# A change to a kernel

A Trainium2 kernel in raw Bass. Each change is traced through the code before it is run; then its result is given, and at the end why.

## The inputs

From the reference program:

~~~python
D_MODEL = 1024
BATCH = 1
SEQ = 128
DEPTH = 1
DEC_BATCH = 1
DEC_SEQ = 256
PAST_LEN = 128
GRID_W = 64
EPS = 1e-6
GLA_HEADS = 4
GLA_DK = 64
GLA_DV = 128
GLA_GATE_RANK = 16
GLA_GATE_NORM = 16.0
GLA_CHUNK = 32
GLA_KEY_W = GLA_HEADS * GLA_DK
GLA_VAL_W = GLA_HEADS * GLA_DV
MLA_HEADS = 4
Q_LORA = 256
KV_LORA = 128
NOPE_DIM = 64
ROPE_DIM = 32
V_DIM = 128
QK_DIM = NOPE_DIM + ROPE_DIM
MLA_OUT_W = MLA_HEADS * V_DIM
ROPE_THETA = 10000.0
ATTN_BLOCK = 128
MIX_W = GLA_VAL_W + MLA_OUT_W
IN_WIDTHS = (GLA_KEY_W, GLA_KEY_W, GLA_VAL_W, GLA_VAL_W, GLA_GATE_RANK, GLA_GATE_RANK, Q_LORA, KV_LORA, ROPE_DIM)
D_IN = sum(IN_WIDTHS)
N_EXPERTS = 64
TOP_K = 8
N_GROUPS = 8
TOPK_GROUPS = 4
D_EXPERT = 256
ROUTED_SCALE = 2.5
MOE_BLOCK = 128
kernel_name = 'hybrid_gla_mla_moe_diffusion_step'
~~~

The reference program's inputs, by name, type and shape:

~~~text
x_prompt: float32 [1, 128, 1024]
x_sample: float32 [1, 256, 1024]
c: float32 [1, 1024]
state_gla_fwd: float32 [1, 1, 4, 64, 128]
state_gla_bwd: float32 [1, 1, 4, 64, 128]
cache_mla_ckv: float32 [1, 1, 128, 128]
cache_mla_krope: float32 [1, 1, 128, 32]
c_ctx: float32 [1024]
w_ada: float32 [1, 1024, 6144]
b_ada: float32 [1, 6144]
g_norm1: float32 [1, 1024]
g_norm2: float32 [1, 1024]
w_in: float32 [1, 1024, 1984]
w_gk_fwd: float32 [1, 16, 256]
b_gk_fwd: float32 [1, 256]
w_gk_bwd: float32 [1, 16, 256]
b_gk_bwd: float32 [1, 256]
g_gla_out: float32 [1, 128]
g_q_lora: float32 [1, 256]
w_uq: float32 [1, 256, 384]
g_kv_lora: float32 [1, 128]
w_ukv: float32 [1, 128, 768]
g_qk_q: float32 [1, 96]
g_qk_k: float32 [1, 96]
w_out: float32 [1, 1024, 1024]
w_router: float32 [1, 1024, 64]
b_router: float32 [1, 64]
w_exp_gate: float32 [1, 64, 1024, 256]
w_exp_up: float32 [1, 64, 1024, 256]
w_exp_down: float32 [1, 64, 256, 1024]
w_sh_gate: float32 [1, 1024, 256]
w_sh_up: float32 [1, 1024, 256]
w_sh_down: float32 [1, 256, 1024]
~~~

## The kernel

This version passes the check below. Parts that the changes do not touch are left out, as marked.

~~~python
from contextlib import ExitStack
import numpy as np
import concourse.bass as bass
from concourse import mybir
F32 = mybir.dt.float32
F32R = mybir.dt.float32r
BF16 = mybir.dt.bfloat16
I32 = mybir.dt.int32
ALU = mybir.AluOpType
ACT = mybir.ActivationFunctionType
AX = mybir.AxisListType
P = 128
D = 1024
NC = D // P
NT = 3
TOK = NT * P
EPS = 1e-6
GH, GDK, GDV = 4, 64, 128
MH, NOPE, ROPE, VD = 4, 64, 32, 128
# ... lines 20 to 40 left out
def shape_constants():
    i = np.arange(P)
    ident = np.eye(P, dtype=np.float32)
    before = (i[:, None] <= i[None, :]).astype(np.float32)
    after = (i[:, None] >= i[None, :]).astype(np.float32)
# ... lines 46 to 66 left out
    first = quarter < np.where(wide, 3, 2)
    ranks = np.where(first, unit - 1, FREE - unit)
    ranks[0] = np.where(first[0], FREE, FREE + 1)
# ... lines 70 to 95 left out
for _n, _w in (("g_gla_out", GDV), ("g_q_lora", QL), ("g_kv_lora", KL), ("g_qk_q", QK), ("g_qk_k", QK), ("b_router", NE)):
# ... lines 97 to 101 left out
def rows_pc(w, n):
    return w.rearrange("(p c) n -> p c n", c=NC)
def build(nc, A, O):
    ctx = ExitStack()
    with ctx:
        base = (nc.sbuf_base + 63) // 64 * 64
        def at(name, off, shape, dt=F32):
            return nc.alloc_sbuf_tensor_at(name, shape, dt, offset=base + int(off * KB))
        def sem(name):
            return ctx.enter_context(nc.semaphore(name))
        keep = at("keep", 0, [P, KEEP_W])
        small = at("small", 2.5, [P, 600])
        x_sb = at("x_sb", 10, [P, NT, D])
        prob = at("prob", 10, [P, MH, TOK])
        cqT = at("cqT", 16, [P, 2, TOK])
# ... lines 117 to 124 stand in the diff
        val = at("val", 50.875, [P, 4, MH, VD])
        key = at("key", 58.875, [P, 4, MH, QK])
        qry = at("qry", 64.875, [P, NT, MH, QK])
        keyT = at("keyT", 69.375, [QK, MH, 4 * P])
        qryT = at("qryT", 77.375, [QK, MH, TOK])
        tconst = at("tconst", 83.375, [P, CONST_W - KEEP_W - LATE_W])
        rows = at("rows", 87.25, [P, ROW_W])
        krope = at("krope", 90.25, [P, 4, ROPE])
        ckvn = at("ckvn", 90.75, [P, 4, KL])
# ... lines 134 to 137 left out
        w_g = at("w_g", 140, [P, NC, 512])
        w_out = at("w_out", 124, [P, NC, D])
# ... lines 140 to 144 left out
        state0 = at("state0", 118, [P, 2, 2, GDV])
        state1 = at("state1", 120, [P, 4, 2, GDV])
        ada1 = at("ada1", 156, [P, NC, 2, 512])
        ada2 = [at("ada2a", 156, [P, 2 * D]), at("ada2b", 179, [P, 2 * D])]
        w_uq = at("w_uq", 164, [P, 2, MH * QK])
        w_ukv = at("w_ukv", 167, [P, MH * (NOPE + VD)])
        modrow = at("modrow", 171, [P, 2, 512])
        g2m = at("g2m", 175, [P, 512])
        v_sb = at("v_sb", 187, [P, NT, GH * GDV])
        g_sb = at("g_sb", 193, [P, NT, GH * GDV])
        qkT = at("qkT", 199, [P, 4, TOK])
        stateP = at("stateP", 199, [P, 2, 2, GH, GDV])
# ... lines 157 to 163 stand in the diff
        for n, (_, w) in CW.items():
            if n not in KEEP + LATE:
                TCW[n] = (o, w)
                o += w
        def tc(n):
            return tconst[:, TCW[n][0]:TCW[n][0] + TCW[n][1]]
        def row(n):
            return rows[:, RW[n][0]:RW[n][0] + RW[n][1]]
        small_used = [0]
# ... lines 173 to 196 left out
        ss2, v2, r2, t2 = sm(2, NT), sm(2, NT), sm(2, NT), sm(2, NT)
        ssk, vk, rk, tk = sm(4, MH), sm(4, MH), sm(4, MH), sm(4, MH)
        ssq, vq, rq, tq = sm(NT, MH), sm(NT, MH), sm(NT, MH), sm(NT, MH)
        sso, vo, ro, to = sm(NT, MH), sm(NT, MH), sm(NT, MH), sm(NT, MH)
        nmax, psum_p, rden = sm(NT, MH), sm(NT, MH), sm(NT, MH)
        gsm = sm(3, 12)
        gex = sm(3, 12)
        gtot = sm(2, NT)
        gqs = at("gqs", 9.0, [P, QK])
        ps = ctx.enter_context(nc.psum_tensor("ps", [P, 8, 512], F32))
        names = ("consts_in x_in cols_in w_mla_in w_qk_in w_v_in w_g_in w_u_in cache_in state_in brow_in bank0_zero modrow_zero "
                 "w_out_in silu_ready mod1_sb modT_done xn_ready h_ready xT_done xT_sb proj_done proj_sb "
# ... lines 209 to 221 stand in the diff
        sq3 = at("sq3", 186, [P, D])
        h2 = at("h2", 34, [P, NT, D])
        h2T = at("h2T", 62, [P, NC, TOK])
        xg = at("xg", 10, [P, 2, D])
        slot_row = at("slot_row", 9, [P, 2], I32)
        w_shgu = at("w_shgu", 94, [P, 2, NC, DE])
        w_shd = at("w_shd", 174, [P, 2, D])
        sh_sil = at("sh_sil", 61, [P, DE])
        sh_a = [at(f"sh_a{t}", 58 + t, [P, DE]) for t in range(NT)]
        sh_aT = [at(f"sh_aT{t}", (201, 202, 123)[t], [P, 2, P]) for t in range(NT)]
        acc = at("acc", 34, [P, NT, D])
# ... lines 233 to 239 left out
        raw_dn = [[at(f"raw_dn{k}{j}", ((110, 156), (164, 26))[k][j], [P, 2, D]) for j in range(2)] for k in range(2)]
        yhigh = at("yhigh", 124, [P, 2, D], F32R)
        ylow = at("ylow", 132, [P, 2, D], F32R)
        xs = at("xs", 62, [P, NC, PAIR])
        ys = at("ys", 70, [P, 2, D], F32R)
        yscaled = at("yscaled", 70, [P, 2, D])
# ... lines 246 to 258 left out
        gt2 = at("gt2", 18, [P, 2, D])
        h2_dram = nc.dram_tensor("h2_spill", [TOK, D], F32, kind="Internal").ap()
        mod_dram = nc.dram_tensor("mod_spill", [4, 2, D], F32, kind="Internal").ap()
# ... lines 262 to 295 left out
        names2 = ("x1_in w_router_in shgu_in shd_in late_in x1_ready sq_done h2_ready "
# ... lines 297 to 299 left out
                 "turned ast_ready y_done yh_done yl_done scat_done acc_done").split()
# ... lines 301 to 308 left out
                + [f"keyT{h}" for h in range(MH)] + [f"qryT{h}" for h in range(MH)]
                + ["A00", "A01", "kendT0", "kendT1", "U0", "U1", "p0T", "o0"] + [f"p1T{h}" for h in range(MH)]
                + ["A10", "A11", "pv0", "pv1", "o1", "mT00", "mT01"] + [f"p2T{h}" for h in range(MH)]
                + ["A20", "A21", "pv2", "mT10", "mT11", "o2", "mT20", "mT21"]
                + ["pos", "key", "tabR", "tabP", "tabG", "tabJ", "tabK", "start"])
        misc_no = {n: k for k, n in enumerate(misc)}
        act_misc = ("kendT0", "kendT1", "U0", "U1", "p0T")
        freed_no, freed_all = {}, 0
        for n in misc:
# ... lines 318 to 324 stand in the diff
        hr = [f"{n}{t}{x}" for t in range(NT) for n, x in (("h", 0), ("h", 1), ("r", ""))] \
            + [f"sa{t}" for t in range(NT)]
        hr_no = {n: k for k, n in enumerate(hr)}
        NADA = 16
        def mbank(n, w=512):
            return ps[:, 5 + misc_no[n] % 3, 0:w]
        def pbank(n, w=512):
            return ps[:, proj_no[n] % 4, 0:w]
        def wbank(n):
# ... lines 334 to 348 left out
        def _(sp):
            def load(dst, src, s, n=16):
                sp.dma_start(dst, src).then_inc(S[s], n)
            load(keep[:, 0:P], A["c_keep"][:, 0:P], "consts_in")
            load(x_sb[:, 0, :], A["x_prompt"][0], "x_in")
            load(x_sb[:, 1:3, :], A["x_sample"][0].rearrange("(t p) d -> p t d", p=P), "x_in")
            load(cols[:, 0:44], A["c_cols"], "cols_in")
            w_ada = rows_pc(A["w_ada"][0], 6 * D)
            w_in = A["w_in"][0].rearrange("(c p) n -> p c n", p=P)
            low, high = slice(0, NC // 2), slice(NC // 2, NC)
            for h in range(2):
                for c in range(NC):
                    if h:
                        sp.wait_ge(S["ada1_used"], c + 1)
                    cols_ = w_ada[:, c, 0:2 * D].rearrange("p (j n) -> p j n", j=2)[:, :, h * 512:(h + 1) * 512]
                    sp.dma_start(ada1[:, c], cols_).then_inc(ada1_in[c], 16)
                if not h:
                    load(w_mla[:, low], w_in[:, low, 1536:1984], "w_mla_in")
            load(w_qk[:, low], w_in[:, low, 0:512], "w_qk_in")
            load(w_mla[:, high], w_in[:, high, 1536:1984], "w_mla2_in")
            load(w_qk[:, high], w_in[:, high, 0:512], "w_qk2_in")
            load(tconst[:], A["c_trunk"], "consts_in")
            load(keep[:, P:], A["c_keep"][:, P:], "consts_in")
            load(rows[:], A["c_rows"].partition_broadcast(P), "consts_in")
            load(wgk[:], A["c_wgk"], "consts_in")
            load(krope[:, 3, :], A["cache_mla_krope"][0, 0], "cache_in")
            load(ckvn[:, 3, :], A["cache_mla_ckv"][0, 0], "cache_in")
            load(w_v[:], w_in[:, :, 512:1024], "w_v_in")
            load(w_g[:], w_in[:, :, 1024:1536], "w_g_in")
            sp.wait_ge(S["ada1_used"], 2 * NC)
            load(w_uq[:], A["w_uq"][0].rearrange("(p c) n -> p c n", c=2), "w_u_in")
            load(w_ukv[:], A["w_ukv"][0], "w_u_in")
            bias = A["b_ada"][0:1, 2 * D:].rearrange("a (j n m) -> a j n m", n=4, m=512)
            sp.wait_ge(S["modrow_zero"], 1)
            for n in range(4):
                load(modrow[32 * n:32 * n + 2], bias[:, :, n].partition_broadcast(2), "brow_in")
            for n in range(2):
                load(g2m[32 * n:32 * n + 2], A["g_norm2"][0:1, n * 512:(n + 1) * 512].partition_broadcast(2), "brow_in")
            for k in range(NADA):
                j, c = k // NC, k % NC
# ... lines 389 to 394 stand in the diff
                    load(state0[:, 1], A["state_gla_bwd"][0, 0].rearrange("(b h) k v -> (h k) b v", h=2), "state_in")
# ... lines 396 to 408 stand in the diff
            for s in range(2):
                load(gt1[:, s], mod_dram[0, s:s + 1].partition_broadcast(P), "gt1_in")
            for s in range(2):
                load(add2[:, s], mod_dram[1, s:s + 1].partition_broadcast(P), "nm_in")
                load(mul2[s][:], mod_dram[2, s:s + 1].partition_broadcast(P), "nm_in")
            sp.wait_ge(S["misc_act"], 4)
            for d, name in ((0, "new_fwd"), (1, "new_bwd")):
                sp.dma_start(O[name][0, 0].rearrange("(b h) k v -> (h k) b v", h=2), state1[:, d]).then_inc(S["out_done"], 16)
            sp.wait_ge(S["misc_done"], misc_no["pv2"] + 1)
            sp.dma_start(x1[:, 1:3, :], A["x_sample"][0].rearrange("(t p) d -> p t d", p=P)).then_inc(S["x1_in"], 16)
            sp.wait_ge(S["misc_done"], misc_no["o2"] + 1)
            sp.wait_ge(S["out_done"], 64)
            sp.dma_start(w_router[:], rows_pc(A["w_router"][0], NE)).then_inc(S["w_router_in"], 16)
# ... lines 422 to 427 left out
            def gate_up_of(e):
                return A["c_gate_up"][e].rearrange("p (c n) -> p c n", c=NC)
            def down_of(e):
                return A["w_exp_down"][0, e].rearrange("(p c) n -> p c n", c=2)
# ... lines 432 to 434 left out
            sp.dma_start(w_shgu[:, 0], rows_pc(A["w_sh_gate"][0], DE)).then_inc(S["shgu_in"], 16)
            sp.dma_start(w_shgu[:, 1], rows_pc(A["w_sh_up"][0], DE)).then_inc(S["shgu_in"], 16)
            sp.dma_start(late[:], A["c_late"]).then_inc(S["late_in"], 16)
# ... lines 438 to 448 left out
            sp.dma_start(w_shd[:], A["w_sh_down"][0].rearrange("(p c) n -> p c n", c=2)).then_inc(S["shd_in"], 16)
# ... lines 450 to 484 left out
        def _(pe):
            def mm(out, l, r, first, last):
                return nc.tensor.matmul(out, l, r, start=first, stop=last)
# ... lines 488 to 495 left out
            def open_proj(n):
                k = proj_no[n]
                if k >= 4:
                    pe.wait_ge(S["proj_sb"], k - 3)
                return pbank(n)
            ada_next = [0]
            def ada(n=1):
                for _ in range(n):
                    k = ada_next[0]
                    if k >= NADA:
                        return
                    j, c = k // NC, k % NC
                    pe.wait_ge(ada2_in[k % 2], 16 * (k // 2 + 1))
                    if j and c == 0:
                        pe.wait_ge(S["ada2_sb"], j)
                    for n in range(4):
                        last = mm(ps[32 * n:32 * n + 2, 4, :], silu_c[:, c, :], ada2[k % 2][:, n * 512:(n + 1) * 512], c == 0, c == NC - 1)
                    last.then_inc(S["ada2_done"], 1)
                    ada_next[0] += 1
# ... lines 515 to 531 left out
            def token_rows(n, t, w, cs=range(NC)):
                o = (open_proj(n) if cs[0] == 0 else pbank(n))[:, 0:w.shape[2]]
                for c in cs:
                    if n == "mla0":
                        pe.wait_ge(S["h_ready"], c + 1)
                    last = mm(o, hT[:, c, t * P:(t + 1) * P], w[:, c, :], c == 0, c == NC - 1)
                if cs[-1] == NC - 1:
                    last.then_inc(S["proj_done"], 1)
            def qk_rows(k, cs=range(NC)):
                if cs[0] == 0 and k:
                    pe.wait_ge(S["lr_sb"], NT)
# ... lines 543 to 545 left out
                if cs[-1] == NC - 1:
                    last.then_inc(S["proj_done"], 1)
# ... lines 548 to 566 left out
            first, second = range(NC // 2), range(NC // 2, NC)
            pe.wait_ge(S["mod1_sb"], 1)
            token_rows("mla0", 0, w_mla, first)
# ... lines 570 to 572 left out
            token_rows("mla1", 1, w_mla, first)
            for c in range(3, 6):
                ada1_piece(1, c)
            token_rows("mla2", 2, w_mla, first)
# ... lines 577 to 581 left out
            qk_rows(0, first)
            pe.wait_ge(S["w_mla2_in"], 16)
            for t in range(NT):
                token_rows(f"mla{t}", t, w_mla, second)
            pe.wait_ge(S["w_qk2_in"], 16)
            for k in range(4):
                qk_rows(k, second if k == 0 else range(NC))
                if k == 0:
                    pe.wait_ge(S["lr_sb"], NT)
# ... lines 591 to 594 left out
                if k > 1:
                    ada()
                if k == 1:
# ... lines 598 to 614 left out
                    ada()
            pe.wait_ge(S["w_v_in"], 16)
            token_rows("v0", 0, w_v)
            ada(2)
# ... lines 619 to 623 left out
                    mm(o[:, 0:384], ckvnT[:, t * P:(t + 1) * P], w_ukv[:, n * 384:(n + 1) * 384], True, True)\
                        .then_inc(S["misc_done"], 1)
            pe.wait_ge(S["misc_sb"], freed_no["cqT1"])
            for t in range(NT):
                o = open_misc(f"qm{t}")
                for c in range(2):
                    last = mm(o[:, 0:MH * QK], cqT[:, c, t * P:(t + 1) * P], w_uq[:, c, :], c == 0, c == 1)
                last.then_inc(S["misc_done"], 1)
            ada()
            for t in (1, 2):
# ... lines 634 to 642 stand in the diff
                for t in range(4):
                    last = nc.tensor.transpose(o[0:QK, t * P:(t + 1) * P], key[:, t, h, :], ident)
                last.then_inc(S["misc_done"], 1)
            pe.wait_ge(S["qry_ready"], 1)
            for h in range(MH):
                o = open_misc(f"qryT{h}")
                for t in range(NT):
# ... lines 650 to 664 stand in the diff
                o = [open_misc(f"A{t}{par}") for par in range(2)]
                last = [None, None]
                for hh in range(2):
                    for d in range(2):
                        for par in range(2):
                            r = slice(par * GDK, (par + 1) * GDK)
                            last[par] = mm(o[par][:, (hh * 2 + d) * P:(hh * 2 + d + 1) * P],
                                           decay_m[r, d * 2 + hh, t * P:(t + 1) * P],
                                           decay_p[r, d * 2 + hh, t * P:(t + 1) * P], True, True)
                for par in range(2):
                    last[par].then_inc(S["misc_done"], 1)
            def gla_out(t):
                pe.wait_ge(S["attn_ready"], t + 1)
# ... lines 678 to 680 left out
                for h in range(GH):
                    oh = o[:, h * GDV:(h + 1) * GDV]
                    last = mm(oh, attn[:, h % 2, h // 2, 0, :], v_sb[:, t, h * GDV:(h + 1) * GDV], True, not t)
# ... lines 684 to 689 left out
                    o = open_misc(f"p{t}T{h}")
                    pe.wait_ge(S["prob_ready"], 4 + (t - 1) * MH + h + 1)
                    for k in range(NT):
                        last = nc.tensor.transpose(o[:, k * P:(k + 1) * P], prob[:, h, k * P:(k + 1) * P], ident)
                    last.then_inc(S["misc_done"], 1)
            def prob_v(t):
                pe.wait_ge(S["misc_sb"], freed_no[f"p{t}T3"])
                o = open_misc(f"pv{t}")
                for h in range(MH):
# ... lines 699 to 705 stand in the diff
            for n in range(2):
                o = open_misc(f"kendT{n}")
# ... lines 708 to 713 stand in the diff
                o = open_misc(f"U{n}")
                for m in range(2):
                    k = 2 * n + m
                    for h in range(GH):
                        r = h % 2 * GDK
                        last = mm(o[r:r + GDK, (m * 2 + h // 2) * GDV:(m * 2 + h // 2 + 1) * GDV],
                                  kendT[:, k, h // 2, r:r + GDK], v_sb[:, combos[k][1], h * GDV:(h + 1) * GDV], True, True)
                last.then_inc(S["misc_done"], 1)
            pe.wait_ge(S["prob_ready"], 4)
            o = open_misc("p0T")
            for h in range(MH):
# ... lines 725 to 730 stand in the diff
            o = open_misc("pv0")
            for h in range(MH):
                last = mm(o[:, h * VD:(h + 1) * VD], prob0T[:, h, :], val[:, 0, h, :], True, True)
            last.then_inc(S["misc_done"], 1)
            def mixed_t(t):
                pe.wait_ge(S["mix_done"], t + 1)
                for n in range(2):
                    o = open_misc(f"mT{t}{n}")
                    for c in range(4):
                        last = nc.tensor.transpose(o[:, c * P:(c + 1) * P], mixed[:, t, 4 * n + c::NC], ident)
                    last.then_inc(S["misc_done"], 1)
            def out_half(t, n, cs=range(NC)):
                k = wo_no[f"wo{t}{n}"]
                if cs[0] == 0:
                    pe.wait_ge(S["misc_sb"], freed_no[f"mT{t}1"])
                    if k == 0:
                        pe.wait_ge(S["ada2_sb"], 2)
                    elif k < 3:
                        pe.wait_ge(S["proj_sb"], proj_no["s21"] + 1)
                    else:
# ... lines 751 to 756 stand in the diff
            def open_hr(n):
                k = hr_no[n]
                if k < 2:
                    pe.wait_ge(S["proj_sb"], len(proj))
                else:
                    pe.wait_ge(S["hr_sb"], k - 1)
                return hbank(n)
            def h2_t(t):
                pe.wait_ge(S["h2_ready"], t + 1)
# ... lines 766 to 804 left out
            scores(2)
            gla_out(1)
            mixed_t(0)
            pe.wait_ge(S["w_out_in"], 16)
# ... lines 809 to 832 left out
            def gate_slots(first, bank=3):
                for k in range(first == 0, 2) if isinstance(first, int) else range(2):
                    for t in range(NT):
                        g = gmov[:, t, first + k, :] if isinstance(first, int) else gmov[:, t, bass.ds(first + k, 1), :].rearrange("p a b -> p (a b)")
# ... lines 837 to 879 left out
            mm(o[0:NE, 0:1], strict[0:NE, 0:NE], ntile[0:NE], True, True).then_inc(S["misc_done"], 1)
# ... lines 881 to 902 left out
            def tokens_t(half, n, first=False):
                bank = 2 if first and n else 4 + 2 * half + n
# ... lines 905 to 1058 left out
        def _(act):
# ... lines 1060 to 1070 left out
            def take(n, out, w=512, rowsn=P, scale=None):
                act.wait_ge(S["proj_done"], proj_no[n] + 1)
                i = pbank(n, w)[0:rowsn]
                if scale is None:
                    nc.scalar.copy(out, i).then_inc(S["proj_sb"], 1)
                else:
                    nc.scalar.mul(out, i, scale).then_inc(S["proj_sb"], 1)
            nc.scalar.preload_act_table_set("natural_log_exp_and_others")
# ... lines 1079 to 1081 left out
            for t in range(NT):
                i = nc.scalar.activation(sq[:, 0:D], x_sb[:, t, :], ACT.Square, accum_out=ss1[:, t:t + 1])
# ... lines 1084 to 1089 left out
            for t in range(NT):
                act.wait_ge(S["proj_done"], proj_no[f"mla{t}"] + 1)
                nc.scalar.copy(lrM[:, t], pbank(f"mla{t}")[:, 0:32].unsqueeze(1).to_broadcast([P, 4, 32])).then_inc(S["lr_sb"], 1)
                nc.scalar.copy(mla[:, t, :], pbank(f"mla{t}")[:, 32:448]).then_inc(S["proj_sb"], 1)
            act.wait_ge(S["proj_sb"], NT)
# ... lines 1095 to 1098 left out
            root(v2, t2, r2)
            for k in range(2):
                take(f"qk{k}", qkT[:, k, :], TOK, P, GDK ** -0.5)
# ... lines 1102 to 1104 left out
            nc.scalar.activation(decay_p[:], decay_p[:], ACT.Ln, bias=1.0).then_inc(S["gate_l"], 1)
            for k in range(2, 4):
                take(f"qk{k}", qkT[:, k, :], TOK)
            act.wait_ge(S["gate_d"], 1)
            nc.scalar.activation(gex, gsm, ACT.Exp, scale=1.0 / GATE_NORM).then_inc(S["decay_ready"], 1)
            nc.scalar.activation(decay_p[:], decay_m[:], ACT.Exp, scale=1.0 / GATE_NORM).then_inc(S["decay_ready"], 1)
            act.wait_ge(S["decay_ready"], 2)
            nc.scalar.activation(decay_m[:], decay_m[:], ACT.Exp, scale=-1.0 / GATE_NORM).then_inc(S["decay_ready"], 1)
            take("v0", v_sb[:, 0, :])
            root(vk, tk, rk)
# ... lines 1115 to 1121 stand in the diff
            act.wait_ge(S["max_ready"], 1)
            for h in range(MH):
                i = nc.scalar.activation(prob0[:, h, :], pbank("s0")[:, h * P:(h + 1) * P], ACT.Exp,
                                         bias=nmax[:, 0, h:h + 1], accum_out=psum_p[:, 0, h:h + 1])
                i.then_inc(S["prob_ready"], 1)
            act.wait_ge(S["prob_ready"], MH)
            act.sem_inc(S["proj_sb"], 1)
            def gla_copy(n, out):
                act.wait_ge(S["misc_done"], misc_no[n] + 1)
                nc.scalar.copy(out, mbank(n)).then_inc(S["misc_act"], 1)
            for t in (1, 2):
                if t == 2:
                    act.wait_ge(S["misc_done"], misc_no["p1T3"] + 1)
                for h in range(MH):
                    if t == 1 and h == 3:
                        for n in range(2):
                            gla_copy(f"kendT{n}", kendT[:, 2 * n:2 * n + 2].rearrange("p k b j -> p (k b j)"))
                    act.wait_ge(S["max_ready"], 1 + (t - 1) * MH + h + 1)
                    nc.scalar.activation(prob[:, h, :], pbank(f"s{t}{h}", TOK), ACT.Exp,
                                         bias=nmax[:, t, h:h + 1], accum_out=psum_p[:, t, h:h + 1])\
                        .then_inc(S["prob_ready"], 1)
                    act.wait_ge(S["prob_ready"], MH + (t - 1) * MH + h + 1)
                    act.sem_inc(S["proj_sb"], 1)
                if t == 1:
# ... lines 1146 to 1152 stand in the diff
                    act.wait_ge(S["x1_half"], 1)
                    nc.scalar.activation(sq3[:, 0:512], x1[:, t, 0:512], ACT.Square, accum_out=ssa).then_inc(S["sq_half"], 1)
                h = slice(512 if t == 2 else 0, D)
                act.wait_ge(S["x1_ready"], t + 1)
                nc.scalar.activation(sq3[:, h], x1[:, t, h], ACT.Square, accum_out=ss3[:, t:t + 1]).then_inc(S["sq_done"], 1)
                act.wait_ge(S["sq_done"], t + 1)
                root(v3[:, t:t + 1], t3[:, t:t + 1], r3[:, t:t + 1])
            def h2_take(t):
                for n in range(1 if t == 2 else 2):
# ... lines 1162 to 1169 left out
            def shared_silu(t):
# ... lines 1171 to 1173 left out
                nc.scalar.activation(sh_sil[:], wbank(f"sg{t}")[:, 0:DE], ACT.Silu).then_inc(S["sh_sil_ready"], 1)
# ... lines 1175 to 1194 left out
            def silu(p, half):
# ... lines 1196 to 1198 left out
                nc.scalar.activation(sil[:], ps[:, 0, 0:DE], ACT.Silu).then_inc(S["silu_done"], 1)
# ... lines 1200 to 1253 left out
        def _(dve):
# ... lines 1255 to 1268 left out
            def take(n):
                dve.wait_ge(S["misc_done"], misc_no[n] + 1)
                return mbank(n)
            def freed(i):
                i.then_inc(S["misc_sb"], 1)
            def mod_rows(j):
                dve.wait_ge(S["ada2_done"], NC * (j + 1))
                dve.wait_ge(S["brow_in"], 16 * 6)
                m = modrow[0:98, j]
                last = V.tensor_tensor(m, m, ps[0:98, 4, :], ALU.add)
                if j:
                    own(last)
                    for n in range(2):
                        m = modrow[32 * n:32 * n + 2, 1]
                        last = V.scalar_tensor_tensor(m, m, 1.0, g2m[32 * n:32 * n + 2], ALU.add, ALU.mult)
                        own(last) if not n else None
                last.then_inc(S["ada2_sb"], 1)
# ... lines 1286 to 1292 left out
            V.tensor_scalar(v1, ss1, 1.0 / D, EPS, ALU.mult, ALU.add).then_inc(S["rn_in"], 1)
# ... lines 1294 to 1317 left out
            own(V.tensor_scalar(v2[:, 0, :], ss2[:, 0, :], 1.0 / QL, EPS, ALU.mult, ALU.add))
            V.tensor_scalar(v2[:, 1, :], ss2[:, 1, :], 1.0 / KL, EPS, ALU.mult, ALU.add).then_inc(S["rn_in"], 1)
            dve.wait_ge(S["rn_in"], 2)
            i = take("lrT")
            freed(V.tensor_copy(lrT[:], i[:, 0:TOK]))
            root(v2, t2, r2)
# ... lines 1324 to 1332 left out
            dve.wait_ge(S["proj_done"], proj_no["mla2"] + 1)
            for k in range(4):
                i = take(f"z{k}")
                freed(V.tensor_scalar(decay_m[:, k, :], i[:, 0:TOK], gkcol[:, k:k + 1], None, ALU.add))
            i = take("ckvT")
            freed(V.tensor_copy(ckvnT[:], i))
            for c in range(2):
                i = take(f"cqT{c}")
# ... lines 1341 to 1358 left out
            V.tensor_tensor(gsm[:, 1, 0:6].unsqueeze(2), seg_p[:, 0:6, P - 1:P], seg_p[:, 0:6, mid:mid + 1], ALU.subtract)
            V.tensor_scalar(gsm[:, 1, 6:12].unsqueeze(2), seg_p[:, 6:12, mid:mid + 1], -1.0, None, ALU.mult)
            V.tensor_tensor(seg_m, seg_p, seg_p[:, :, mid:mid + 1].to_broadcast([P, 12, P]), ALU.subtract)\
                .then_inc(S["gate_d"], 1)
            for t in range(4):
                for n in range(2):
                    i = take(f"kv{t}{n}")[:, 0:384].rearrange("p (h w) -> p h w", w=NOPE + VD)
                    V.tensor_copy(key[:, t, 2 * n:2 * n + 2, 0:NOPE], i[:, :, 0:NOPE])
                    freed(V.tensor_copy(val[:, t, 2 * n:2 * n + 2, :], i[:, :, NOPE:]))
# ... lines 1368 to 1374 stand in the diff
                V.tensor_tensor(decay_p[:, 2 * d:2 * d + 2, :], decay_p[:, 2 * d:2 * d + 2, :], qkT[:, 0:2, :], ALU.mult)
                last = V.tensor_tensor(decay_m[:, 2 * d:2 * d + 2, :], decay_m[:, 2 * d:2 * d + 2, :], qkT[:, 2:4, :], ALU.mult)
            last.then_inc(S["qe_ready"], 1)
            def qk_norm(z, n, ss, v, t, r, gain, first):
                w = z[:].rearrange("p t h w -> p (t h) w")
                q = sq2[:, 0:n * MH * QK].rearrange("p (a w) -> p a w", w=QK)
# ... lines 1381 to 1386 stand in the diff
                for k in range(2):
                    rot = z[:, 1 + k, :, NOPE:]
                    c = tc("cos")[:, k * ROPE:(k + 1) * ROPE].unsqueeze(1).to_broadcast([P, MH, ROPE])
                    s = tc("sin")[:, k * ROPE:(k + 1) * ROPE].rearrange("p (a b i) -> p a b i", a=2, b=2)
                    a = sq2[:, 0:MH * ROPE].rearrange("p (h w) -> p h w", h=MH)
                    b = sq2[:, MH * ROPE:2 * MH * ROPE].rearrange("p (h w) -> p h w", h=MH)
                    b4 = b.rearrange("p h (a b i) -> p h a b i", a=2, b=2)
                    r4 = rot.rearrange("p h (a b i) -> p h a b i", a=2, b=2)
                    V.tensor_tensor(a, rot, c, ALU.mult)
# ... lines 1396 to 1405 left out
            for h in range(MH):
                i = take(f"keyT{h}")
                freed(V.tensor_copy(keyT[:, h, :], i[0:QK, :]))
            for h in range(MH):
                i = take(f"qryT{h}")
# ... lines 1411 to 1417 left out
            def g(kind, d, b, t):
                k = d * 6 + b * 3 + t
                return gex[:, kind, k:k + 1]
            dve.wait_ge(S["state_in"], 32)
            dve.wait_ge(S["zero_ready"], 1)
            for d in range(2):
                near = 1 if d == 0 else 2
                for b in range(2):
                    for hh in range(2):
# ... lines 1427 to 1433 stand in the diff
            def maxima(t, heads=range(MH)):
                for h in heads:
                    dve.wait_ge(S["proj_done"], proj_no[f"s{t}{h}"] + 1)
                    V.tensor_reduce(nmax[:, t, h:h + 1], pbank(f"s{t}{h}", TOK), AX.X, ALU.max, negate=True)\
                        .then_inc(S["max_ready"], 1)
            def gla_masks(t):
                if t:
                    dve.wait_ge(S["misc_done"], misc_no[f"o{t - 1}"] + 1)
                m = tc("before")[:, 0:1]
                for par in range(2):
                    i = take(f"A{t}{par}").rearrange("p (a d j) -> p a d j", a=2, d=2)
                    masks = tconst[:, TCW["before"][0]:TCW["before"][0] + 2 * P].rearrange("p (d j) -> p d j", d=2)
                    freed(V.tensor_tensor(attn[:, par], i, masks.unsqueeze(1).to_broadcast([P, 2, 2, P]), ALU.mult))
            def gla_take(t):
                i = take(f"o{t}")
                freed(V.tensor_copy(mixed[:, t, 0:512], i))
# ... lines 1450 to 1455 stand in the diff
            def pv_take(t):
                dve.wait_ge(S["prob_ready"], MH + t * MH)
                own(V.reciprocal(rden[:, t, :], psum_p[:, t, :]))
                i = take(f"pv{t}").rearrange("p (h w) -> p h w", h=MH)
                freed(V.tensor_tensor(mixed[:, t, 512:].rearrange("p (h w) -> p h w", h=MH), i,
                                      rden[:, t, :].unsqueeze(2).to_broadcast([P, MH, VD]), ALU.mult))
            def mix_a(t):
                dve.wait_ge(S["misc_sb"], freed_no[f"o{t}"])
                own(V.tensor_tensor(osq[:], mixed[:, t, 0:512], mixed[:, t, 0:512], ALU.mult))
                own(V.tensor_reduce(sso[:, t, :], osq[:].rearrange("p (h w) -> p h w", h=GH), AX.X, ALU.add))
                V.tensor_scalar(vo[:, t], sso[:, t], 1.0 / GDV, EPS, ALU.mult, ALU.add).then_inc(S["rn_in"], 1)
            def mix_b(t):
                root(vo[:, t], to[:, t], ro[:, t])
                dve.wait_ge(S["mix_ready"], t + 1)
                dve.wait_ge(S["misc_sb"], freed_no[f"pv{t}"])
                og = mixed[:, t, 0:512].rearrange("p (h w) -> p h w", h=GH)
                own(V.tensor_tensor(og, og, ro[:, t, :].unsqueeze(2).to_broadcast([P, GH, GDV]), ALU.mult))
                V.tensor_tensor(mixed[:, t, 0:512], mixed[:, t, 0:512], g_sb[:, t, :], ALU.mult).then_inc(S["mix_done"], 1)
            def mixed_take(t):
# ... lines 1475 to 1482 stand in the diff
            def far_state(d):
                near, far = (1, 2) if d == 0 else (2, 1)
                for b in range(2):
                    own(V.scalar_tensor_tensor(state1[:, 2 + d, b, :], state0[:, d, b, :], g(2, d, b, near), state1[:, 2 + d, b, :],
                                               ALU.mult, ALU.add))
                    for hh in range(2):
                        r = slice(hh * GDK, (hh + 1) * GDK)
                        last = V.tensor_scalar(stateP[r, far - 1, d, 2 * b + hh, :], state1[r, 2 + d, b, :], g(0, d, b, far)[r], None, ALU.mult)
                last.then_inc(S["smp_ready"], 1)
# ... lines 1492 to 1498 left out
            maxima(2, range(2))
            gla_take(1)
            mixed_take(0)
            maxima(2, range(2, MH))
# ... lines 1503 to 1510 left out
            def residual(t, ns=range(2)):
                s = min(t, 1)
                for n in ns:
# ... lines 1514 to 1525 left out
                    if t == 2:
                        V.tensor_tensor(h2[:, t, h], x1[:, t, h], mul2[s][:, h], ALU.mult).then_inc(S["xm_ready"], 1)
            def norm2(t):
                s = min(t, 1)
                r = r3[:, t:t + 1]
                if t == 2:
                    dve.wait_ge(S["sq_half"], 1)
                    own(V.tensor_scalar(va, ssa, 1.0 / D, EPS, ALU.mult, ALU.add))
                dve.wait_ge(S["sq_done"], t + 1)
                V.tensor_scalar(v3[:, t:t + 1], ss3[:, t:t + 1], 1.0 / D, va if t == 2 else EPS, ALU.mult, ALU.add).then_inc(S["rn_in"], 1)
# ... lines 1536 to 1540 left out
                own(V.scalar_tensor_tensor(h2[:, t], x1[:, t], r, mul2[s][:], ALU.mult, ALU.mult))
# ... lines 1542 to 1623 left out
            i = take("pos")
            freed(V.scalar_tensor_tensor(posp, i[:, 0:NT * NE].rearrange("p (t e) -> p t e", t=NT), 1.0, picked, ALU.add, ALU.mult))
            i = take("key")
# ... lines 1627 to 1632 left out
            i = take("tabR")
# ... lines 1634 to 1650 left out
            i = take("tabP")
# ... lines 1652 to 1658 left out
            i = take("tabG")
# ... lines 1660 to 1669 left out
            i = take("tabJ")
# ... lines 1671 to 1678 left out
            freed(gates(take("tabK"), 0, NMAIN))
# ... lines 1680 to 1704 left out
            i = take("start")
# ... lines 1706 to 1860 left out
        def _(pool):
# ... lines 1862 to 1865 left out
            pool.wait_ge(S["proj_sb"], proj_no["mla2"] + 1)
            for t in range(NT):
                i = G.tensor_copy(krope[:, t, :], mla[:, t, QL + KL:])
                i.then_inc(S["pool_chain"], 1)
            pool.wait_ge(S["pool_chain"], NT)
            for t in range(4):
                i = G.tensor_copy(key[:, t, :, NOPE:], krope[:, t, :].unsqueeze(1).to_broadcast([P, MH, ROPE]))
                i.then_inc(S["pool_chain"], 1)
            pool.wait_ge(S["pool_chain"], NT + 4)
# ... lines 1875 to 1888 stand in the diff
                for half in range(2):
                    G.indirect_dma_start(xg[:, half], None, h2_dram, bass.IndirectOffsetOnAxis(ap=slot_row[:, half:half + 1], axis=0),
                                         bounds_check=TOK - 1, oob_is_err=False)\
                        .then_inc(xg_in[half], 16)
            pool.wait_ge(S["h2_ready"], 1)
            G.memset(xg[:], 0.0).then_inc(S["pool_chain"], 1)
            pool.wait_ge(S["pool_chain"], NT + 5)
            pool.wait_ge(S["h2_out"], 16 * NT)
            pool.wait_ge(S["first_row"], 1)
# ... lines 1898 to 1912 left out
_OUTS = [("y_prompt", (1, P, D)), ("y_sample", (1, 2 * P, D)), ("new_fwd", (1, 1, GH, GDK, GDV)),
         ("new_bwd", (1, 1, GH, GDK, GDV)), ("new_ckv", (1, 1, P, KL)), ("new_krope", (1, 1, P, ROPE))]
_WHOLE = ("x_prompt", "x_sample", "state_gla_fwd", "state_gla_bwd", "cache_mla_ckv", "cache_mla_krope", "w_ada", "b_ada",
          "g_norm2", "w_in", "w_uq", "w_ukv", "w_out", "w_router", "w_exp_down", "w_sh_gate",
          "w_sh_up", "w_sh_down")
def kernel(**inputs):
# ... lines 1919 to 1926 left out
    arrays["c_cols"] = _np.ascontiguousarray(_np.concatenate(
        [pc(a["c_ctx"]), pc(a["c"][0]), cp(a["g_norm1"][0]), cp(a["b_ada"][0, 0:D]), cp(a["b_ada"][0, D:2 * D]),
# ... lines 1929 to 1943 left out
    A = {n: nc.dram_tensor(f"in_{n}", v.shape, _mybir.dt.from_np(v.dtype), kind="ExternalInput").ap()
         for n, v in arrays.items()}
    O = {n: nc.dram_tensor(f"out_{n}", s, _mybir.dt.float32, kind="ExternalOutput").ap() for n, s in _OUTS}
    build(nc, A, O)
    r = _run(nc, [{f"in_{n}": v for n, v in arrays.items()}], core_ids=[0])
    return tuple(r.results[0][f"out_{n}"] for n, _ in _OUTS)
~~~

## The check

Each version is built for the chip and then run in the instruction-level simulator with its race detector on. The run must end, and the outputs must be finite and agree with the reference within bounds. A version can fail by a data race, a semaphore race, a deadlock, NaN or inf, wrong values, a read of memory that it has not written, or a refusal by the build. The simulator fills memory that was never written with NaN and refuses most reads of bytes that still belong to an earlier tile.

## Change 1, to the kernel above

~~~diff
--- before.py
+++ after.py
@@ -117,8 +117,8 @@
         ckvnT = at("ckvnT", 19, [P, 4 * P])
         hT = at("hT", 22, [P, NC, TOK])
         probT = at("probT", 22, [P, MH, NT, P])
-        prob0 = at("prob0", 28, [P, MH, P])
-        prob0T = at("prob0T", 30, [P, MH, P])
+        prob0 = at("prob0", 16, [P, MH, P])
+        prob0T = at("prob0T", 18, [P, MH, P])
         mixedT = at("mixedT", 156, [P, NC, 2 * P])
         mixed = at("mixed", 34, [P, NT, D])
         mla = at("mla", 46, [P, NT, QL + KL + ROPE])
@@ -157,7 +157,7 @@
         mod1 = at("mod1", 34, [P, 2, 256])
         sq = at("sq", 42, [P, D])
         sq2 = at("sq2", 34, [P, 4 * MH * QK])
-        osq = at("osq", 20, [P, GH * GDV])
+        osq = at("osq", 184, [P, GH * GDV])
         ident, strict, ones = (keep[:, k * P:(k + 1) * P] for k in range(3))
         slotrow = keep[:, 3 * P:3 * P + PAIR]
         TCW, o = {}, 0
@@ -209,13 +209,13 @@
                  "ada1_used misc_done misc_sb misc_act rn_in rn_ln rn_out cqn_ready ckv_ready gate_e gate_l gate_d "
                  "decay_ready qe_ready kend_ready smp_ready krope_ready key_ready qry_ready max_ready prob_ready "
                  "silu_g mix_ready ada2_done ada2_sb dve_chain act_chain pool_chain out_done zero_ready w_mla2_in w_qk2_in mod_cols mod_out gt1_in nm_in x10_in wo_done wo_sb hr_done hr_sb "
-                 "mix_done lr_sb attn_ready").split()
+                 "mix_done lr_sb attn_ready w_out2_in g2_act").split()
         S = {n: sem(n) for n in names}
         ada1_in = [sem(f"ada1_in{k}") for k in range(NC)]
         ada2_in = [sem(f"ada2_in{k}") for k in range(2)]
         gt1 = at("gt1", 164, [P, 2, D])
         add2 = at("add2", 172, [P, 2, D])
-        mul2 = [at("mul2p", 16, [P, D]), at("mul2s", 180, [P, D])]
+        mul2 = [at("mul2p", 28, [P, D]), at("mul2s", 180, [P, D])]
         xtmp = at("xtmp", 118, [P, D])
         w_router = at("w_router", 122, [P, NC, NE])
         x1 = at("x1", 46, [P, NT, D])
@@ -318,7 +318,7 @@
             freed_all += n not in act_misc
             freed_no[n] = freed_all
         proj = ([f"mla{t}" for t in range(NT)] + [f"qk{k}" for k in range(4)] + [f"v{t}" for t in range(NT)]
-                + [f"g{t}" for t in range(NT)] + ["s0"] + [f"s{t}{h}" for t in (1, 2) for h in range(MH)])
+                + ["g0", "g1", "s0"] + [f"s1{h}" for h in range(MH)] + ["g2"] + [f"s2{h}" for h in range(MH)])
         proj_no = {n: k for k, n in enumerate(proj)}
         wo = [f"wo{t}{n}" for t in range(NT) for n in range(2)] + [f"sg{t}" for t in range(NT)]
         wo_no = {n: k for k, n in enumerate(wo)}
@@ -389,6 +389,9 @@
                 if k > 1:
                     sp.wait_ge(S["ada2_done"], k - 1)
                 sp.dma_start(ada2[k % 2][:], w_ada[:, c, (2 + 2 * j) * D:(4 + 2 * j) * D]).then_inc(ada2_in[k % 2], 16)
+                if k == 12:
+                    sp.wait_ge(S["proj_done"], proj_no["v2"] + 1)
+                    load(w_out[:, low], rows_pc(A["w_out"][0], D)[:, low], "w_out_in")
                 if k == 7:
                     sp.wait_ge(S["proj_done"], proj_no["qk3"] + 1)
                     load(state0[:, 0], A["state_gla_fwd"][0, 0].rearrange("(b h) k v -> (h k) b v", h=2), "state_in")
@@ -396,13 +399,13 @@
                     sp.wait_ge(S["ckv_ready"], 1)
                     sp.dma_start(O["new_ckv"][0, 0], ckvn[:, 0, :]).then_inc(S["out_done"], 16)
                     sp.dma_start(O["new_krope"][0, 0], mla[:, 0, QL + KL:]).then_inc(S["out_done"], 16)
-            sp.wait_ge(S["proj_done"], proj_no["g2"] + 1)
-            load(w_out[:], rows_pc(A["w_out"][0], D), "w_out_in")
             sp.wait_ge(S["ada2_sb"], 2)
             for j in range(2):
                 for n in range(4):
                     sp.dma_start(mod_dram[2 * j + n // 2, :, n % 2 * 512:(n % 2 + 1) * 512], modrow[32 * n:32 * n + 2, j])\
                         .then_inc(S["mod_out"], 16)
+            sp.wait_ge(S["proj_done"], proj_no["g2"] + 1)
+            load(w_out[:, high], rows_pc(A["w_out"][0], D)[:, high], "w_out2_in")
             sp.wait_ge(S["out_done"], 32)
             load(x1[:, 0, :], A["x_prompt"][0], "x10_in")
             sp.wait_ge(S["mod_out"], 16 * 8)
@@ -634,9 +637,8 @@
                 token_rows(f"v{t}", t, w_v)
                 ada(2)
             pe.wait_ge(S["w_g_in"], 16)
-            for t in range(2):
-                token_rows(f"g{t}", t, w_g)
-                ada(2)
+            token_rows("g0", 0, w_g)
+            ada(2)
             pe.wait_ge(S["key_ready"], 1)
             for h in range(MH):
                 o = open_misc(f"keyT{h}")
@@ -650,15 +652,14 @@
                     last = nc.tensor.transpose(o[0:QK, t * P:(t + 1) * P], qry[:, t, h, :], ident)
                 last.then_inc(S["misc_done"], 1)
             ada()
-            token_rows("g2", 2, w_g)
-            ada()
+            token_rows("g1", 1, w_g)
             pe.wait_ge(S["misc_sb"], freed_no["qryT3"])
             o = open_proj("s0")
             for h in range(MH):
                 last = mm(o[:, h * P:(h + 1) * P], qryT[:, h, 0:P], keyT[:, h, 0:P], True, True)
             last.then_inc(S["proj_done"], 1)
-            def scores(t):
-                for h in range(MH):
+            def scores(t, heads=range(MH)):
+                for h in heads:
                     o = open_proj(f"s{t}{h}")
                     mm(o[:, 0:TOK], qryT[:, h, t * P:(t + 1) * P], keyT[:, h, P:], True, True).then_inc(S["proj_done"], 1)
             def gla_scores(t):
@@ -699,7 +700,8 @@
                     for k in range(NT):
                         last = mm(o[:, h * VD:(h + 1) * VD], probT[:, h, k, :], val[:, 1 + k, h, :], k == 0, k == NT - 1)
                 last.then_inc(S["misc_done"], 1)
-            scores(1)
+            scores(1, range(3))
+            ada()
             pe.wait_ge(S["qe_ready"], 1)
             gla_scores(0)
             pe.wait_ge(S["kend_ready"], 1)
@@ -708,6 +710,9 @@
                 for m in range(4):
                     last = nc.tensor.transpose(o[:, m * P:(m + 1) * P], kend[:, 2 * n + m // 2, m % 2, :], ident)
                 last.then_inc(S["misc_done"], 1)
+            ada(2)
+            scores(1, (3,))
+            token_rows("g2", 2, w_g, range(4))
             pe.wait_ge(S["misc_act"], 2)
             pe.wait_ge(S["proj_sb"], proj_no["v2"] + 1)
             for n in range(2):
@@ -725,6 +730,7 @@
                 last = nc.tensor.transpose(o[:, h * P:(h + 1) * P], prob0[:, h, :], ident)
             last.then_inc(S["misc_done"], 1)
             gla_out(0)
+            token_rows("g2", 2, w_g, range(4, NC))
             prob_t(1)
             gla_scores(1)
             pe.wait_ge(S["misc_act"], 5)
@@ -751,6 +757,8 @@
                         pe.wait_ge(S["wo_sb"], k - 2)
                 o = wbank(f"wo{t}{n}")
                 for c in cs:
+                    if k == 0 and c == 4:
+                        pe.wait_ge(S["w_out2_in"], 16)
                     last = mm(o, mixedT[:, c, t % 2 * P:(t % 2 + 1) * P], w_out[:, c, n * 512:(n + 1) * 512], c == 0, c == NC - 1)
                 if cs[-1] == NC - 1:
                     last.then_inc(S["wo_done"], 1)
@@ -1115,7 +1123,7 @@
             take("v1", v_sb[:, 1, :])
             root(vq, tq, rq)
             take("v2", v_sb[:, 2, :])
-            for t in range(NT):
+            for t in range(2):
                 act.wait_ge(S["proj_done"], proj_no[f"g{t}"] + 1)
                 nc.scalar.activation(g_sb[:, t, :], pbank(f"g{t}"), ACT.Silu).then_inc(S["proj_sb"], 1)
             nc.scalar.preload_act_table_set("natural_log_exp_and_others")
@@ -1146,7 +1154,11 @@
                     for n in range(2):
                         gla_copy(f"U{n}", state1[:, 2 * n:2 * n + 2].rearrange("p k b j -> p (k b j)"))
                     gla_copy("p0T", prob0T[:].rearrange("p h q -> p (h q)"))
+                    take("g2", g_sb[:, 2, :])
                 root(vo[:, t - 1], to[:, t - 1], ro[:, t - 1])
+            act.wait_ge(S["proj_sb"], proj_no["g2"] + 1)
+            nc.scalar.activation(g_sb[:, 2, :], g_sb[:, 2, :], ACT.Silu).then_inc(S["g2_act"], 1)
+            nc.scalar.preload_act_table_set("natural_log_exp_and_others")
             root(vo[:, 2], to[:, 2], ro[:, 2])
             def norm2(t):
                 if t == 2:
@@ -1368,7 +1380,6 @@
             for t in range(NT):
                 i = take(f"qm{t}")
                 freed(V.tensor_copy(qry[:, t].rearrange("p h w -> p (h w)"), i[:, 0:MH * QK]))
-            mod_rows(0)
             dve.wait_ge(S["decay_ready"], 3)
             dve.wait_ge(S["proj_sb"], proj_no["qk3"] + 1)
             for d in range(2):
@@ -1381,6 +1392,8 @@
                 own(V.tensor_tensor(q, w, w, ALU.mult))
                 own(V.tensor_reduce(ss.rearrange("p t h -> p (t h)"), q, AX.X, ALU.add))
                 V.tensor_scalar(v, ss, 1.0 / QK, EPS, ALU.mult, ALU.add).then_inc(S["rn_in"], 1)
+                if first:
+                    mod_rows(0)
                 root(v, t, r)
                 own(V.tensor_tensor(w, w, r.rearrange("p t h -> p (t h)").unsqueeze(2).to_broadcast([P, n * MH, QK]), ALU.mult))
                 own(V.tensor_tensor(w, w, gain.unsqueeze(1).to_broadcast([P, n * MH, QK]), ALU.mult))
@@ -1427,7 +1440,6 @@
                         r = slice(hh * GDK, (hh + 1) * GDK)
                         last = V.tensor_scalar(stateP[r, near - 1, d, 2 * b + hh, :], state0[r, d, b, :], g(0, d, b, near)[r], None, ALU.mult)
             own(last)
-            mod_rows(1)
             dve.wait_ge(S["proj_done"], proj_no["s0"] + 1)
             V.tensor_reduce(nmax[:, 0, :], pbank("s0").rearrange("p (h k) -> p h k", h=MH), AX.X, ALU.max, negate=True)\
                 .then_inc(S["max_ready"], 1)
@@ -1450,6 +1462,8 @@
             def prob_take(t):
                 if t == 2:
                     dve.wait_ge(S["misc_done"], misc_no["pv1"] + 1)
+                else:
+                    dve.wait_ge(S["proj_done"], proj_no["g2"] + 1)
                 for h in range(MH):
                     i = take(f"p{t}T{h}")
                     freed(V.tensor_copy(probT[:, h].rearrange("p k q -> p (k q)"), i[:, 0:TOK]))
@@ -1475,8 +1489,10 @@
                 for n in range(2):
                     i = take(f"mT{t}{n}").rearrange("p (c j) -> p c j", c=4)
                     freed(V.tensor_copy(mixedT[:, 4 * n:4 * n + 4, t % 2 * P:(t % 2 + 1) * P], i))
-            maxima(1)
+            maxima(1, range(3))
             gla_masks(0)
+            maxima(1, (3,))
+            mod_rows(1)
             gla_take(0)
             prob_take(1)
             dve.wait_ge(S["misc_act"], 4)
@@ -1875,14 +1891,18 @@
             pool.sem_inc(S["krope_ready"], 1)
             pool.wait_ge(S["qe_ready"], 1)
             G.memset(stateP[:], 0.0).then_inc(S["zero_ready"], 1)
-            for t in range(NT):
-                pool.wait_ge(S["proj_sb"], proj_no[f"g{t}"] + 1)
+            def gain(t):
                 gw = g_sb[:, t, :].rearrange("p (h w) -> p h w", h=GH)
                 G.tensor_tensor(gw, gw, row("g_gla_out").unsqueeze(1).to_broadcast([P, GH, GDV]), ALU.mult)\
                     .then_inc(S["mix_ready"], 1)
+            for t in range(2):
+                pool.wait_ge(S["proj_sb"], proj_no[f"g{t}"] + 1)
+                gain(t)
             for t in range(NT):
                 pool.wait_ge(S["misc_sb"], freed_no[f"A{t}1"])
                 G.tensor_tensor(attn[:, :, :, 0], attn[:, :, :, 0], attn[:, :, :, 1], ALU.add).then_inc(S["attn_ready"], 1)
+            pool.wait_ge(S["g2_act"], 1)
+            gain(2)
             def gather(p):
                 pool.wait_ge(S["row_ready"], p + 1)
                 pool.sem_inc(S["row_taken"], 1)
~~~

### Trace

1. Hunks in order:
- `prob0`, `prob0T` move to 16 and 18 KiB.
- `osq` moves to 184, and `mul2[0]` moves from 16 to 28.
- Semaphores `w_out2_in` and `g2_act` are added.
- `proj` places `g2` between `s13` and `s20`.
- SP loads `w_out` in halves, low after `v2`, high after `g2`.
- PE delays and splits `g2`, splits `scores(1)`, and moves `ada` calls.
- PE `out_half` waits on `w_out2_in`.
- ACT copies raw `g2` and applies Silu later.
- DVE moves `mod_rows(0)` and `mod_rows(1)`, gates `prob_take(1)` on `g2`, and splits `maxima(1)`.
- Pool performs `gain(2)` after the `attn` adds.

2. Projection indices and banks: mla 0-2, qk 3-6, v 7-9, `g0` 10, `g1` 11, `s0` 12, `s10`-`s13` 13-16, `g2` 17, `s20`-`s23` 18-21. Banks modulo 4: `s0` 0, `s10` 1, `s11` 2, `s12` 3, `s13` 0, `g2` 1, `s20` 2. PE issues in exactly this order. ACT increments `proj_sb` in this order too: `g0`, `g1` (12), `s0` (13), `s10`-`s13` (17), `take("g2")` (18), then `s20` (19). `s21` keeps index 19, so the `wo` gate stays at 20; the total stays 22.

3. Could `g2` overwrite bank 1 while `s10` is being read? `open_proj` waits `proj_sb` >= 14, which ACT posts after its `s10` exp, itself after DVE's `max_ready`. Between the halves of `g2`, PE writes only misc banks 5-7 (`U0`, `U1`, `p0T`, `o0`). The Trainium skill's PSUM page confines the clear by a first matmul to its own bank, so the open sum survives. The second half uses `pbank`, starts at c=4 without `start`, and posts `proj_done` at c=7.

4. Does the interleaving deadlock? PE issues `s10`-`s12`, which need `proj_sb` 10, 11, 12; ACT supplies these from `v2`, `g0`, `g1`. Then A00, A01 and kendT0 follow. kendT1 reuses A00's bank; DVE runs `maxima(1, range(3))` and `gla_masks(0)` with no need of `s13`. ACT at h=3 copies kendT first, then needs `max_ready` 5. PE issues `ada(2)` and `s13` before `wait_ge(S["misc_act"], 2)`, and DVE reaches `maxima(1, (3,))` after the masks. ACT then finishes `s13`, copies U0, U1, p0T, and waits for `g2`. PE's second half follows `gla_out(0)`, needing Pool's `attn_ready` 1 and U0's bank. Pool needs only `g0`, `g1` and A01 freed, since `gain(2)` moved behind the adds. The chain moves.

5. Ada counting. Removed: two after `g1`, one after `g2`. Added: one after `s12`, two after kendT. The sum is unchanged, and all precede `s13`. `mod_rows(1)` waits `ada2_done` 16 on DVE after `s13`, so it depends on nothing PE still owes. At k=8 PE waits `ada2_sb` 1. The moved `mod_rows(0)` needs k=0..7, plus earlier DVE work, among it `decay_ready` 3, qk copies, kv and qm takes. ACT reaches `decay_ready` 3 before `take("v0")`; `rn_in` is posted before `mod_rows(0)`, so ACT's `root` is not blocked by it. The call values for `first` are left out; the name points to one of two calls. Either position works for the waits.

6. Is `hT` (22-34 KiB) still alive when overwritten? `probT` covers 22-28. `prob_take(1)` now waits `proj_done` >= 18, the full `g2`. `prob0` formerly at 28 moved out. `mul2[0]` at 28-32 is loaded by SP after its `g2` wait. Both overwrites come after the last read.

7. New homes. `prob0` 16-18 lies in `cqT` (16-19), last read by qm, ahead of `s0` on PE; ACT writes it after `max_ready`, which follows `s0`. `prob0T` 18-20 overlaps `cqT` and `ckvnT` (19-21); both last reads precede p0T, whose `misc_done` gates the copy. `prob` is 10-16, adjacent and not overlapping. `mul2[0]` no longer shares 16-20.

8. `osq` 184-186 lies within `ada2b` (179-187). First write is `mix_a(0)`, called after `gla_take(0)` as the o0 free wait shows; that is behind `mod_rows(1)`, which waits for all 16 ada reads. `mul2s` ends at 184 and `sq3` starts at 186: exact fit.

9. `mul2[0]` against later owners: `raw_dn[1][1]` covers 26-34. Its load and gate are left out. Its partner buffer at 164 shares bytes with `gt1`, used by the residuals, but this proves no order for 26. This remains an unseen point, without a printed fault.

10. `w_out` low is 124-140, high is 140-156, exactly `w_g`. High waits for `g2`, the last `w_g` reader. Low waits for `v2`; the address of `w_v` is left out, while its 16 KiB size matches 124-140. PE waits `w_out_in` 16 before `wo`, and `if k == 0 and c == 4` guards chunk 4 in the first output. Later outputs follow on PE if `wo00` is completed first; the call list is left out. Each semaphore receives one DMA of 16, so no partial counts mix. SP's k=12 wait for `v2` cannot hold PE, since `v2` precedes the ada pieces after it.

11. Silu of `g2`: the copy writes `g_sb[:, 2, :]`, posting 18. `wait_ge(S["proj_sb"], 18)` precedes Silu. The later sequencer increments follow waits on `prob_ready` from exps queued behind the copy; the skill describes ScalarE's queue as strict FIFO, and this closes the same-engine read. `g2_act` orders Silu before Pool's `gain(2)`, and `mix_ready` 3 orders `mix_b(2)`. Could Pool block earlier mixes? Gains 0 and 1 come before the adds; the third follows A21's masks, needed for o2 anyway. The Silu table switch is followed by the ln/exp preload before `root(vo[:, 2])`.

12. `mod_rows` reads bank 4: at j=0 PE's next write waits `ada2_sb` 1, and at j=1 all ada writes are finished; `wo00` waits `ada2_sb` 2. `modrow` is sent out after `ada2_sb` 2, and `gt1`/`add2` overwrite it only after `mod_out` 128. `mixedT` over `ada2a` comes after `mod_rows(1)` too.

13. No printed line yields a fault. The riskiest new access is the `probT` write over live `hT`, closed by `dve.wait_ge(S["proj_done"], proj_no["g2"] + 1)`. Residual doubt is the unseen owners of 28-32 KiB and 124-140 KiB. The forecast is a pass.

Verdict before the run: it passes the check (chance of passing: 84 in 100).

### Result

The version passed the check. It also gave the right result on a Trainium2 chip.

## Why change 1 passed

A near version failed with a data race:

~~~text
RaceCondition: Single-core race (core 0)
WRITE(mul2p_105) without proper synchronization with prior op WRITE(prob0T_58) which is Activation instruction #60, but this WRITE is only synchronized with Activation instructions through #58. The current op is SDMA packets on HWDGE queue of SP (qSPDynamicHW) engines 0,1,2,3,4,5,6,7,8,9,10,11,12,13,14,15 (#74 on engine 0).
Prior Instruction I-3325 : ACT TensorCopy wait:S[misc_done]>=34 out=[dt.float32@prob0T_58_set:[[512, 128], [1, 512]]] in=[dt.float32@ps_set+2560:[[4096, 128], [1, 512]]]  update:S[misc_act]++1
[cut]
~~~

From that version to this one:

~~~diff
--- before.py
+++ after.py
@@ -216,5 +216,5 @@
         gt1 = at("gt1", 164, [P, 2, D])
         add2 = at("add2", 172, [P, 2, D])
-        mul2 = [at("mul2p", 16, [P, D]), at("mul2s", 180, [P, D])]
+        mul2 = [at("mul2p", 28, [P, D]), at("mul2s", 180, [P, D])]
         xtmp = at("xtmp", 118, [P, D])
         w_router = at("w_router", 122, [P, NC, NE])
~~~

The easiest place to break is the reuse of 16 to 20 KiB. `prob0` and `prob0T` now sit at 16 and 18, and `prob0T` is 4 × 128 × 4 = 2048 bytes, so it fills 18 to 20. `mul2p` is 4 KiB. At its old offset 16 it would cover both.

SP loads `mul2[0]` after `sp.wait_ge(S["proj_done"], proj_no["g2"] + 1)`, `ada2_sb`, `out_done` and `mod_out`. None of these waits for the ACT copy `gla_copy("p0T", ...)`. PE finishes `g2` after `gla_out(0)`, and `o0` shares its misc bank with `U0`, so PE's order reaches back only to the `U0` copy. The `U1` and `p0T` copies come later on ACT. The near version's message says exactly this: the write of `mul2p` is synchronized through Activation #58, while `prob0T` is written by #60.

The one differing line, `at("mul2p", 28, [P, D])`, moves the load to 28 to 32. There it meets `hT` (22 to 34), whose last projection is `g2`; the `proj_done` wait for 18 covers it. `probT` is 6 KiB and ends at 28, and `prob0` has left 28.

The rule, from the message and the code: a DMA write into reused SBUF must be ordered after every earlier access of those bytes.

The trace in hindsight. Steps 6 and 7 decided it: step 6 closes the load at 28 with SP's `g2` wait, and step 7 notes that `mul2[0]` "no longer shares 16-20". Neither asks whether SP would be ordered after the `p0T` copy, which is the near version's race, and step 13 names `probT` as riskiest instead.



Step 10's reason for the `k == 12` wait is thin. The printed calls after `v2` (2, 2, 1, 1, 2) make 8 pieces. If none of them is a no-op past `NADA`, which the left-out calls could change, 8 of the 16 come before it, and PE needs no piece past 12 there.

Step 5 (the values of `first`), step 9 (`raw_dn` gate) and step 10 (`w_v` address, output call list) rested on left-out lines; the pass settles those doubts for the simulator run.

To carry over. When buffers are moved onto bytes that a later DMA load reuses, check that the load's semaphore waits cover the last access of each new occupant, including copies on another engine that the awaited matmul does not depend on.
